# A change to a kernel

A Trainium2 kernel in Tile. Each change is traced through the code before it is run; then its result is given, and at the end why.

## The inputs

From the reference program:

~~~python
D_MODEL = 1024
BATCH = 1
SEQ = 512
DEPTH = 1
GRID_W = 64
CTX_LEN = 256
EPS = 1e-6
N_MOD = 6
HG_HEADS = 8
HG_DK = 128
HG_DV = 128
HG_WIDTH = HG_HEADS * HG_DK
HG_CHUNK = 32
CONV_WIDTH = D_MODEL
CONV_K = 3
N_HEADS = 16
N_KV_HEADS = 4
HEAD_DIM = 64
GQA_GROUP = N_HEADS // N_KV_HEADS
ATTN_WIDTH = N_HEADS * HEAD_DIM
KV_WIDTH = N_KV_HEADS * HEAD_DIM
Q_BLOCK = 128
ROPE_THETA = 10000.0
ATTN_SCALE = HEAD_DIM ** -0.5
N_BRANCHES = 3
IN_SPLITS = (HG_WIDTH,) * 5 + (CONV_WIDTH,) * 3 + (ATTN_WIDTH, KV_WIDTH, KV_WIDTH) + (D_MODEL,) * N_BRANCHES
IN_WIDTH = 5 * HG_WIDTH + 3 * CONV_WIDTH + ATTN_WIDTH + 2 * KV_WIDTH + N_BRANCHES * D_MODEL
N_EXPERTS = 16
EXPERT_FF = 1024
CAPACITY_FACTOR = 2
DEPTH_2 = 2
N_MIXERS = 2
N_LAYERS_A = (DEPTH_2 + 1) // 2
N_LAYERS_B = DEPTH_2 // 2
MLA_HEADS = 8
QK_NOPE = 128
QK_ROPE = 64
V_DIM = 128
Q_LORA = 384
KV_LORA = 256
SWA_HEADS = 16
SWA_KV_HEADS = 4
SWA_HEAD_DIM = 64
WINDOW = 128
D_FF = 4 * D_MODEL
BLOCK_Q = 128
def setup_inputs(seed=0):
    out = dict(first_inputs(seed))
    for name, value in second_inputs(seed + 1).items():
        if name != "x":
            out[name + "_2"] = value
    return out
def setup_inputs(seed=0):
    import zlib
    import numpy as np
    out = dict(_drawn_inputs(seed))
    spreads = {}
    factors = {'ctx': 6.885,
     'c_ctx': 2.835,
     'norm2_g': 2.966,
     'hg_norm_g': 4.711,
     'q_norm_g': 8.0,
     'k_norm_g': 8.0,
     'g_mix_2': 6.463,
     'mla_g_q_2': 8.0,
     'mla_g_kv_2': 8.0,
     'swa_b_qkv_2': 8.0,
     'swa_sinks_2': 145.909,
     'swa_b_o_2': 31.294}
    for name, (base, spread) in spreads.items():
        noise = np.random.default_rng([zlib.crc32(name.encode()), seed]).standard_normal(out[name].shape)
        drawn = base * np.exp(spread * noise) if base else spread * noise
        out[name] = jnp.asarray(drawn.astype(out[name].dtype))
    for name, factor in factors.items():
        out[name] = (out[name] * factor).astype(out[name].dtype)
    return out
~~~

## The kernel

This version passes the check below. Parts that the changes do not touch are left out, as marked.

~~~python
from contextlib import ExitStack
from itertools import islice
import numpy as np
import concourse.bass as bass
import concourse.tile as tile
from concourse import mybir
from concourse._compat import with_exitstack
F32 = mybir.dt.float32
F32R = mybir.dt.float32r
I32 = mybir.dt.int32
U8 = mybir.dt.uint8
AF = mybir.ActivationFunctionType
OP = mybir.AluOpType
AX = mybir.AxisListType
PSUM = bass.MemoryType.PSUM
D = 1024
S = 512
CTX = 256
ALL, HALVES = slice(0, S), (slice(0, S // 2), slice(S // 2, S))
KT = 8
# ... lines 21 to 27 stand in the diff
    f = np.float32
    rows = S // 64
    row = np.repeat(np.arange(rows), 64).astype(f)
    col = np.tile(np.arange(64), rows).astype(f)
    inv = np.power(f(10000.0), -np.arange(0, 32, 2, dtype=f) / f(32)).astype(f)
    ang = np.concatenate([row[:, None] * inv, col[:, None] * inv], axis=-1).astype(f)
    p = np.arange(128)
    pair = (p % 64) // 2
    rope = np.stack([np.cos(ang.astype(np.float64)).astype(f)[:, pair].T,
                     np.sin(ang.astype(np.float64)).astype(f)[:, pair].T], axis=1)
    perm = np.zeros((128, 2, 128), f)
    for m in range(128):
        perm[m ^ 1, 0, m] = -1.0 if m % 2 == 0 else 1.0
        perm[m ^ 32, 1, m] = -1.0 if (m % 64) < 32 else 1.0
    sel = np.zeros((128, 128), f)
    for q in range(128):
        sel[q, q % 32] = 1.0
    dist = 128 + p[:, None] - np.arange(256)[None, :]
    dist = np.where((dist >= 0) & (dist < 128), dist, 1e32).astype(f)
    inv2 = np.power(f(10000.0), -np.arange(32, dtype=f) / f(32)).astype(f)
    s = np.arange(32)
    masks = [(((s[:, None] // m) ^ (s[None, :] // m)) == 1) for m in (16, 8, 4, 2, 1)]
    masks = np.concatenate([np.tile(x, (4, 1)) for x in masks], axis=1).astype(f)
    eye = np.tile(np.eye(32, dtype=f), (4, 1))
    big = np.concatenate([sel, eye, inv2[p % 32][:, None], (p % 64 + 1)[:, None], perm.reshape(128, -1),
                          dist, rope.reshape(128, -1)], axis=1).astype(f)
    return np.ascontiguousarray(big), np.ascontiguousarray(masks)
N_FEW = 128 + 32 + 2
N_BIG = N_FEW + 256 + 256
class Flow:
    def __init__(self, k, raw_bufs=3, part_bufs=3):
        self.k = k
        self.plan = []
        self.pos = self.loaded = self.parted = 0
        self.nraw, self.nparts, self.bufs = raw_bufs, part_bufs, part_bufs
        self.raw, self.parts = {}, {}
        self.engines = ("act", "dve")
    def add(self, key, w, pieces, rows=None):
        self.plan.append((key, w, pieces, rows))
    def load(self):
        nc, k = self.k.nc, self.k
        _, w, pieces, rows = self.plan[self.loaded]
        r0, r1 = rows or (0, w.shape[0])
        kt = (r1 - r0) // 128
        t = k.p_raw.tile([128, kt, 128], F32, tag="raw", name="raw", bufs=self.nraw)
        o = 0
        for c0, n in pieces:
            nc.sync.dma_start(t[:, :, o:o + n], w[r0:r1, c0:c0 + n].rearrange("(k p) f -> p k f", p=128))
            o += n
        assert o == 128
        self.raw[self.loaded] = t
        self.loaded += 1
    def part(self, pool=None):
        k = self.k
        pool, bufs = (pool, 1) if pool else (k.p_raw, self.bufs)
# ... lines 83 to 93 left out
        self.parts[self.parted] = (hi, lo)
        self.parted += 1
    def fill(self, parts=True):
        n, there = len(self.plan), self.loaded
        more = True
        while more:
            more = False
            if self.parted < self.loaded and (self.parted < there or self.parted <= self.pos):
                if len(self.parts) < (self.nparts if parts is True else parts):
                    self.part()
                    more = True
            if self.loaded < n and self.loaded - self.parted < self.nraw:
                self.load()
                more = True
# ... lines 108 to 114 left out
class Kernel:
    def __init__(self, ctx, tc, I, out):
        self.ctx, self.tc, self.nc, self.I, self.out = ctx, tc, tc.nc, I, out
        nc = self.nc
        ctx.enter_context(tc.manual_schedule())
        self.pc = ctx.enter_context(tc.tile_pool(name="const", bufs=1))
# ... lines 121 to 152 left out
    def turn_bank(self):
        return self.p_turn.tile([128, S], F32, tag="tr", name="tr", bufs=2)
    def pool(self, es, name, bufs=1, **kw):
        return es.enter_context(self.tc.tile_pool(name=name, bufs=bufs, reuse_waits="tile", **kw))
    def pad(self, pool, n):
        pool.tile([128, n // 4], F32, name="pad")
    def ps(self, n=S, name="mm"):
# ... lines 160 to 168 left out
    def first_constants(self, pin):
# ... lines 170 to 172 left out
        self.ident = self.pc.tile([128, 128], F32, name="ident")
        self.ts(self.ident, jp, 0.0, None, OP.is_equal)
# ... lines 175 to 209 left out
        nc, I = self.nc, self.I
# ... lines 211 to 225 left out
    def vectors(self, pin, name, items):
# ... lines 227 to 239 left out
        def turn():
            ps = self.ps(128, "vt")
            nc.tensor.transpose(ps, st, self.ident)
# ... lines 243 to 247 left out
    def condition_vectors(self, pin):
        I = self.I
        self.v = {}
        return self.vectors(pin, "vec0", [("c", I["c"][0], 1), ("c_ctx", I["c_ctx"], 1), ("c_2", I["c_2"][0], 1)])
    def first_vectors(self, pin):
        I = self.I
# ... lines 254 to 257 left out
        I, pin = self.I, self.p_first
# ... lines 259 to 272 left out
    def first_mods(self, pool, bufs):
        w = self.I["ada_w"][0]
        loads, held = [], []
        def load():
            k = len(loads)
            if k < KT:
                t = pool.tile([128, KT, 2, 128], F32, tag="modw", name="modw", bufs=bufs)
                for q in range(2):
                    c = slice(q * D + k * 128, q * D + k * 128 + 128)
                    self.nc.sync.dma_start(t[:, :, q], w[:, c].rearrange("(k p) f -> p k f", p=128))
                loads.append(t)
        def products(k):
            t, ps = loads[k], self.ps(256, "mod")
# ... lines 286 to 291 left out
        def sums(k):
            sb, ps = held.pop(0), self.ps(256, "mod")
# ... lines 294 to 297 left out
        return load, products, sums
    def mod_load(self, pool, tag, bufs, queue):
# ... lines 300 to 302 left out
        queue.dma_start(t, w[:, j * 128:j * 128 + 256].rearrange("(k p) f -> p k f", p=128))
        return i, j, t
    def modulate(self, pool, n, bufs, bank, cuts=1, late=2):
        held, ready, left, now = [], [], [n], []
        def more():
            if left[0] and len(ready) < bufs:
                left[0] -= 1
                ready.append(self.mod_load(pool, "modw", bufs, self.nc.sync))
        def finish():
            i, j, c, s = held.pop(0)
            ps = bank()
            for q in range(2):
                self.mm(ps[:, q * 128:(q + 1) * 128], s[:, q * 128:(q + 1) * 128], self.mean[D])
            self.stt(self.mods[i][:, j:j + 2, c:c + 1], ps.rearrange("p (q c) -> p q c", c=128)[:, 0:2, 0:1],
                     -2.0 * D, self.mod_bias[i][:, j:j + 2, None], OP.mult, OP.add)
        def products(i, j, t, k0, k1, sb):
            c = 2 if i else 0
            for k in range(k0, k1):
                w, x = t[:, k, :], self.cs[:, k, c:c + 1]
                if k:
                    self.stt(sb, w, x, sb, OP.mult, OP.add)
                else:
                    self.ts(sb, w, x, None, OP.mult)
            if k1 == KT:
                held.append((i, j, c, sb))
        def take():
            if now:
                a, *rest = now.pop()
                b = a + KT // cuts
                products(*rest[:3], a, b, rest[3])
                if b < KT:
                    now.append((b, *rest))
                return
            if held and (len(held) == late or not ready and not left[0]):
                finish()
            more()
            if ready:
                sb = pool.tile([128, 256], F32, tag="modsum", name="modsum", bufs=late)
                now.append((0, *ready.pop(0), sb))
                if bufs > 1:
                    take()
        for _ in range(bufs - 1):
            more()
        return take
# ... lines 347 to 350 left out
    def rstd(self, pool, ps, n=S, tag="rstd", bufs=2):
# ... lines 352 to 354 left out
    def rstd_in(self, y, t, ps, eps=None):
        col, eps = (self.eps2, EPS * EPS) if eps else (self.eps, EPS)
        self.act(y, ps, AF.Ln, scale=-2.0, bias=col)
# ... lines 358 to 362 left out
    def tokens_in(self, pool):
        nc, I = self.nc, self.I
        self.xt = []
        for t in range(6):
            x = pool.tile([128, D], F32, name=f"xt{t}")
            src = I["x"][0, t * 128:(t + 1) * 128, :] if t < 4 else I["ctx"][0, (t - 4) * 128:(t - 3) * 128, :]
            nc.sync.dma_start(x, src)
            self.xt.append(x)
    def tokens_norm(self, pool):
# ... lines 372 to 374 left out
        def squares(t):
            a, b = self.xt[t:t + 2]
# ... lines 377 to 380 left out
        def scale(t):
            a, b = self.xt[t:t + 2]
# ... lines 383 to 397 left out
    def tokens_turned(self, k, pool, P):
        nc = self.nc
        x = pool.tile([128, S + CTX], F32, tag="xn", name="xn", bufs=2)
        for t0, n, e in ((0, S, "act"), (4, CTX, "dve")):
            ps = P["tr"].tile([128, S], F32, tag="tr", name="tr")[:, 0:n]
            for t in range(n // 128):
                nc.tensor.transpose(ps[:, t * 128:(t + 1) * 128], self.xt[t0 + t][:, k * 128:(k + 1) * 128], self.ident)
            self.copy(x[:, t0 * 128:t0 * 128 + n], ps, e)
        return x
    def split(self, pool, src, n=S, tag="h", bufs=None, e=("act", "pool")):
# ... lines 408 to 410 left out
        self.copy(hi, src, e[0])
        self.tt(lo, src, hi.bitcast(F32), OP.subtract, e[1])
# ... lines 413 to 428 left out
    def start(self, ph, phc, pin, P):
        nc, f = self.nc, self.flow
        vec0 = self.condition_vectors(pin)
        bufs = 4
        load, mod_products, mod_sums = self.first_mods(pin, bufs)
        self.first_constants(pin)
        self.tokens_in(pin)
        load()
        self.first_tables()
        vec1 = self.first_vectors(pin)
        for _ in range(3):
            f.load()
            load()
# ... lines 442 to 453 left out
        slabs, done = [], [0, 0, 0]
        def products(end):
            for i, (hi, lo) in enumerate(slabs):
                for k in range(done[i], end):
# ... lines 458 to 461 left out
                done[i] = end
        for k in range(KT):
# ... lines 464 to 467 left out
            if k + 1 < KT:
                load()
# ... lines 470 to 475 left out
            elif k == 4:
                for _ in range(3):
                    f.load()
# ... lines 479 to 490 left out
    def more(self):
# ... lines 492 to 511 left out
        ps = self.ps(S, key[0])
# ... lines 513 to 536 left out
            pp = p.tile([128, 2, S], F32, tag=f"P{d}", name="P", bufs=2)
# ... lines 538 to 558 left out
        ps = self.product(("u6", j), self.h)
# ... lines 560 to 565 left out
        ps = self.product(("q", j), self.h)
# ... lines 567 to 573 left out
        ps = self.product(("u7", j), self.h)
# ... lines 575 to 587 left out
        ps = self.product(("g", j), self.h)
# ... lines 589 to 604 left out
        ps = self.product(("u5", j), self.h)
# ... lines 606 to 613 left out
    def transposed(self, src, dst, n, e="act"):
        for a in range(0, n, 4):
            b = min(n, a + 4)
            ps = self.ps(S, "tr") if a else self.turn_bank()
            for i in range(a, b):
                self.nc.tensor.transpose(ps[:, (i - a) * 128:(i - a + 1) * 128], src[:, i * 128:(i + 1) * 128],
                                         self.ident)
# ... lines 621 to 667 left out
            s = ss[d] = p.tile([128, 4, C], F32, tag=f"S{d}", name="S", bufs=1)
# ... lines 669 to 765 left out
    def mixers(self, P):
        a = self.pd.tile([8, 128, S], F32, name="a_dram")
        b = self.pd.tile([8, 128, S], F32, name="b_dram")
        with ExitStack() as es:
            P["p"] = self.pool(es, "hgrn")
            cores, st = [], None
            for j in range(10):
# ... lines 773 to 788 left out
                if j == 1:
                    self.more()
# ... lines 791 to 793 left out
    def kv_plan(self):
# ... lines 795 to 797 left out
        for j in range(EARLY):
            self.flow.add(("gate", 1, j), w, [(10752 + j * 128, 128)])
# ... lines 800 to 823 left out
    def attn_kv(self, P):
# ... lines 825 to 828 left out
        self.gates = {i: self.pd.tile([n, 128, S], F32, name=f"gates{i}") for i, n in ((1, EARLY), (2, 8))}
# ... lines 830 to 885 left out
        for j in range(EARLY):
            ps = self.product(("gate", 1, j), self.h)
            yield
            t = p.tile([128, S], F32, tag="ag", name="gate", bufs=1)
# ... lines 890 to 899 left out
    def attn_keys(self, pk):
# ... lines 901 to 906 left out
        def load(i):
            x = new("k_raw")
            for s in range(2):
                for o in range(2):
                    nc.scalar.dma_start(x[64 * o:64 * o + 64, s], self.k_dram[i, 64 * s:64 * s + 64])
            raw.append(x)
# ... lines 913 to 920 left out
        def values():
# ... lines 922 to 925 left out
        return lambda: load(0), parts, lambda: load(1), values
    def attn_order(self):
        return [("gate", 2, 0), ("gate", 2, 1), ("aq", 2), ("aq", 3), ("gate", 2, 2), ("aq", 4), ("gate", 2, 3),
                ("aq", 5), ("gate", 2, 4), ("aq", 6), ("aq", 7), *(("gate", 2, j) for j in range(5, 8))]
# ... lines 930 to 933 left out
    def attn_products(self, P, keys, then):
        for key in keys:
            hi, lo = self.flow.next(key)
            other = key in (("aq", 1), ("gate", 2, 1))
# ... lines 938 to 953 left out
        ps = P["tr"].tile([128, S], F32, tag="tr", name="q_st")
# ... lines 955 to 960 left out
        ps = P["tr"].tile([128, S], F32, tag="tr", name="q_rot")
        self.rotate(raw, ps, 0, self.rope_cos, self.rope_sin, p.tile([128, S], F32, tag="rot", name="rot", bufs=1))
# ... lines 963 to 966 left out
    def attn_heads(self, p, P, qs, extra, out):
# ... lines 968 to 988 left out
        def turn(i, b):
# ... lines 990 to 993 left out
            for c in range(4):
                s, kt = divmod(4 * b + c, 6)
                nc.tensor.transpose(ps[:, c * 128:(c + 1) * 128], probs[i, s][0][:, kt * 128:(kt + 1) * 128],
                                    self.ident)
            self.copy(flat[:, b * S:(b + 1) * S], ps, "dve" if b == 1 else "act")
        def values(i):
# ... lines 1000 to 1011 left out
        for i in range(35):
# ... lines 1013 to 1027 left out
            if i >= 3:
                values(i - 3)
        return c
    def attention(self, pout):
        nc = self.nc
        with ExitStack() as es:
            p = self.pool(es, "attn")
            P = self.banks(es, 1, sc=2, tr=2, o=1)
            nc.scalar.preload_act_table_set(EXP_LN)
            self.flow.engines = ("act", "pool")
            qs = [{} for _ in range(8)]
            live = []
            def then(key, ps):
                kind, *_, j = key
                if kind == "gate":
                    t = p.tile([128, S], F32, tag="gate", name="gate", bufs=1)
                    self.act(t, ps, AF.Copy)
                    nc.sync.dma_start(self.gates[2][j], t)
                else:
                    live.append(self.attn_q(j, ps, p, P, qs[j]))
                    next(live[-1])
            first = self.attn_products(P, [("aq", 0), ("aq", 1)], then)
            more = self.attn_products(P, self.attn_order(), then)
            def extra(i, at):
                next(more, None)
                if at == 2:
                    for g in live[-2:]:
                        next(g, None)
            def steps(g, n):
                for _ in range(n):
                    next(g, None)
            steps(first, 10)
            steps(live[0], 2)
            steps(first, 4)
            steps(more, 2)
            steps(live[1], 1)
            steps(more, 1)
            steps(live[0], 1)
            steps(more, 2)
            steps(live[1], 1)
            steps(more, 2)
            steps(live[0], 2)
            steps(more, 6)
            steps(live[1], 1)
            steps(more, 1)
            return self.attn_heads(p, P, qs, extra, pout)
    def merge_plan(self, i):
        I = self.I
        wp = I[("w_proj_a", "w_proj_b", "w_proj_c")[i]][0]
        gate = lambda j: self.flow.add(("gate", i, j), I["w_in"][0], [(9728 + i * 1024 + j * 128, 128)])
# ... lines 1078 to 1085 stand in the diff
        return [*range(EARLY, 8), *range(EARLY)] if i == 1 else range(8)
    def merge(self, i, parts, y, p, work={}, done=None, take=None):
        s = {}
        stored = [j for j in self.merge_order(i) if i and j < self.gates[i].shape[0]]
        loads = iter(stored)
        def gate(j, ps=None):
            s[j] = p.tile([128, S], F32, tag="sg", name="sg", bufs=2 if i == 2 else 3)
            self.act(s[j], ps or self.product(("gate", i, j), self.h), AF.Sigmoid)
        def load():
# ... lines 1095 to 1101 stand in the diff
        for j, ps in zip(early, first):
            gate(j, ps)
        load()
        if i == 2:
            load()
        for n, j in enumerate(self.merge_order(i)):
            if j in stored:
# ... lines 1109 to 1115 stand in the diff
                self.tt(y[j], s[j], ps, OP.mult)
            else:
                self.tt(s[j], s[j], ps, OP.mult)
                self.tt(y[j], y[j], s[j], OP.add)
            s.pop(j)
            if n in work:
                work[n]()
            if n or i == 2:
# ... lines 1124 to 1130 stand in the diff
            x = p.tile([128, S], F32, tag="ld", name="ld", bufs=8)
            self.nc.scalar.dma_start(x, src[k])
            out.append(x)
    def branch_parts(self, src, pool):
        hi, lo = [], []
        for k in range(8):
            a, b = self.split(pool, src[k], tag=f"br{k}", e=("act", "dve"))
            hi.append(a)
            lo.append(b)
        return hi, lo
# ... lines 1141 to 1171 stand in the diff
                first = ps
                take()
                continue
            if j > 1:
                take()
            if j == 1:
                turn(0)
                turn(1)
                done(0, first)
            if j < 7:
                turn(j + 1)
            done(j, ps)
            if j == 1:
                take()
    def norm(self, bank, weights=None):
        weights = weights or [(lambda k: self.ones32, self.mean[D])]
        part = [bank() for _ in weights]
        held, sums = {}, {}
        new = lambda name: self.pn.tile([128, S], F32, tag="nx", name=name, bufs=5)
        def add(k, c):
            for i, (w, _) in enumerate(weights):
                g = 32 * ((k + 2 * i) % 4)
                self.mm(part[i][g:g + 32, c], w(k), held[k][:, c], k < 4, k >= 4 or k == 3)
        def tile(k, c=ALL):
            if k in (2, 4, 6):
                for i in [i for i in held if i < k]:
                    add(i, ALL)
                    held.pop(i)
            if k == KT - 1:
                add(KT - 2, c)
                if c != HALVES[1]:
                    squares(c)
            else:
                square(k, c)
        def square(k, c):
            if k not in held:
                held[k] = new("nsq")
            self.act(held[k][:, c], self.x[k][:, c], AF.Square)
        def squares(c):
            sums[c.start] = [new("npart") for _ in part]
            for i, (ps, x) in enumerate(zip(part, sums[c.start])):
                self.act(x[:, c], ps[:, c], AF.Copy)
                if i == 0:
                    square(KT - 1, c)
        def total(c=ALL):
# ... lines 1217 to 1219 left out
            tot = [bank()[:, c] for _ in weights]
# ... lines 1221 to 1230 left out
    def halves(self, total, gain):
        c = HALVES[0]
        y = self.norm_rstd(next(total(c))[0])
        early = [self.scaled(k, c, gain, y) for k in range(2)]
# ... lines 1235 to 1240 left out
        return [(c, y, early), (HALVES[1], other(), [])]
# ... lines 1242 to 1245 left out
    def first_products(self, ph, gain, shift, ys, keys, banks=()):
        parts = self.h = tuple([ph.tile([128, S], F32R, name=f"h{k}{n}") for k in range(KT)] for n in "hl")
        slabs = [self.flow.next(k, False) for k in keys]
        outs = [self.ps(S, k[0]) for k in keys[len(banks):]] + list(banks)
        def split(k, c, x):
# ... lines 1251 to 1260 left out
        after = None
        for n, (c, y, early) in enumerate(ys):
            y, xs = (after if n else y), list(early)
            for k in range(KT):
                while len(xs) < min(k + 2, KT):
                    xs.append(self.scaled(len(xs), c, gain, y))
                split(k, c, xs[k])
# ... lines 1268 to 1275 left out
    def loads_ahead(self, early):
        I = self.I
        n = sum(EXPERT_BUFS)
        buffers = iter([(early, "ew", EXPERT_BUFS[0])] * EXPERT_BUFS[0])
        def more_buffers(pools, last):
            nonlocal buffers, once
            left, once = list(buffers), last
            order = [(p, "ew", m) for p, m in zip((early, *pools), EXPERT_BUFS) for _ in range(m)]
# ... lines 1284 to 1287 left out
        def send():
            nonlocal sent
            sent += 1
            for pr, m, k in islice(plan, 1):
                pool, tag, bufs = next(buffers)
                t = pool.tile([128, 2, 1024], F32, tag=tag, name="ew", bufs=bufs)
                src = I[m][0, 2 * pr:2 * pr + 2]
                if (pr, m) == (7, "w_down"):
                    t = t.rearrange("p e (k f) -> p e k f", k=4)
                    q, h = divmod(k, 2)
                    for e in range(2):
                        self.nc.sync.dma_start(t[:, e], src[e, h * S:(h + 1) * S, q * 256:(q + 1) * 256].rearrange(
                            "(k r) f -> r k f", k=4))
                else:
                    self.nc.sync.dma_start(t, src[:, k * 128:(k + 1) * 128, :].rearrange("e r f -> r e f"))
# ... lines 1303 to 1310 left out
    def router(self, pool):
        nc, I, p = self.nc, self.I, self.pxs
# ... lines 1313 to 1333 left out
        def turn(k):
            ps = self.P["tr"].tile([128, 4, 128], F32, tag="tr", name="tok_t")
            for t in range(4):
                nc.tensor.transpose(ps[:, t, :], self.x[k][:, t * 128:(t + 1) * 128], self.ident)
            for i in range(2):
                self.copy(tok[i][:, :, k * 128:(k + 1) * 128], ps[:, 2 * i:2 * i + 2], "act" if k % 2 else "dve")
        def tile(k):
            if k == 1:
                weights()
            if k and k % 2 == 0:
                add(k - 2, k - 1)
                turn(k - 2)
                turn(k - 1)
            held[k] = self.pn.tile([128, S], F32, tag="nx", name="rsq", bufs=5)
            self.act(held[k], self.x[k], AF.Square)
# ... lines 1349 to 1381 left out
    def route(self, p, ph, gain, shift, bias, tok, sums, score, send):
# ... lines 1383 to 1391 left out
        for i, e in enumerate(("act", "dve")):
            at = self.ps(S // 2, "affT")
            for t in range(2):
                nc.tensor.transpose(at[0:16, t * 128:(t + 1) * 128], aff[:, 2 * i + t, :], self.ident)
            self.copy(affT[:, i * 256:(i + 1) * 256], at[0:16], e)
        parts = []
# ... lines 1398 to 1417 left out
        for t in range(4):
            nc.tensor.transpose(sl[:, t, :], slot[:, t * 128:(t + 1) * 128], self.ident[32:48, 32:48])
# ... lines 1420 to 1442 left out
    def place_slots(self, p, pr):
        nc = self.nc
        pick = self.pn.tile([128, S], F32, tag="nx", name="pick", bufs=5)[:, 0:128]
        for r in (0, 32):
            nc.vector.tensor_copy(pick[r:r + 16].rearrange("p (a b) -> p a b", b=64),
                                  self.ident[r:r + 16, r + 2 * pr:r + 2 * pr + 2, None].to_broadcast([16, 2, 64]))
        ps = self.ps(S, "sl_rep")
# ... lines 1450 to 1452 left out
        ps = self.ps(S, "af_rep")
# ... lines 1454 to 1456 left out
        nc.vector.scalar_tensor_tensor(junk, ps, 1.0, hot.bitcast(F32), op0=OP.mult, op1=OP.mult, accum_out=w)
        return hot, w
    def experts(self, turns, ew, gain, shift, bias, tok, sums, score):
        nc = self.nc
        mods = self.mods[0]
        send, take = self.send_load, self.take_load
        with ew as es:
# ... lines 1464 to 1493 left out
            for pr in range(8):
# ... lines 1495 to 1519 left out
                for b in range(2):
                    ps = self.ps(S, "hidT")
                    for i in range(4):
                        c = (4 * b + i) * 128
                        nc.tensor.transpose(ps[:, i * 128:(i + 1) * 128], hid[:, c:c + 128], self.ident)
# ... lines 1525 to 1546 left out
            bank = [P["gu"].tile([128, 2, S], F32, tag="gu", name="gu") for _ in range(2)]
            bank = [bank[i][:, q, :] for q in range(2) for i in range(2)]
            stat, total = self.norm(lambda: bank.pop(0), weights)
# ... lines 1550 to 1552 left out
            def down(q, h):
# ... lines 1554 to 1558 left out
            def split(q):
# ... lines 1560 to 1573 left out
            for q in range(4):
                down(q, 0)
                if q:
                    add(q - 1)
                if self.flow.loaded < self.flow.nraw:
                    self.flow.load()
                down(q, 1)
                split(q)
# ... lines 1582 to 1590 left out
    def two_weights(self):
# ... lines 1592 to 1598 left out
        last = self.pt.tile([128, 128], F32, name="g2_128")
        self.pad(self.pt, 128)
        self.ts(last, self.mean[D], t[:, KT - 1:KT], None, OP.mult)
        return [(lambda k: w[:, k, :], last), (lambda k: self.ones32, self.mean[D])]
# ... lines 1603 to 1607 left out
    def mla_plan(self):
        I, f = self.I, self.flow
# ... lines 1610 to 1615 left out
        for h in range(8):
            for name in self.mla_order(h):
                src, *c = {"kn": (ukv, (h * 256, 128)), "vn": (ukv, (h * 256 + 128, 128)), "qn": (uq, (h * 192, 128)),
                           "qr": (uq, (h * 192 + 128, 64), (h * 192 + 320, 64))}[name]
                f.add((name, h), src, c)
        for j in range(8):
            f.add(("mo", j), I["mla_w_o_2"][0], [(j * 128, 128)])
    def mla_order(self, h):
        return ("kn", "vn", "qr", "qn") if h == 0 else ("kn", "qn", "vn") if h % 2 else ("qr", "kn", "qn", "vn")
    def load_positions(self):
        src = self.I["positions_2"]
        self.positions = self.pt.tile([128, S], I32, tag="sin2", name="posi")
        self.nc.scalar.dma_start(self.positions, bass.AP(tensor=src.tensor, offset=src.offset, ap=[[0, 128], [1, S]]))
    def position_tables(self):
        nc = self.nc
        new = lambda name: self.pn.tile([128, S], F32, tag="nx", name=name, bufs=5)
        pi = self.positions
        ang = new("ang")
        nc.vector.tensor_copy(ang, pi)
        self.ts(ang, ang, self.invf, None, OP.mult)
        tau = 2.0 * np.pi
        c1 = 6.28125
        c2 = float(np.float32(tau - c1))
        c3 = float(tau - c1 - c2)
        big = 12582912.0
        out = []
        for name, quarter in (("cos2", 0.25), ("sin2", 0.0)):
            n = new("turns")
            r = self.pt.tile([128, S], F32, tag=name, name=name)
            self.ts(n, ang, float(1.0 / tau), quarter, OP.mult, OP.add)
            self.ts(n, n, big, None, OP.add)
            self.ts(n, n, -big, None, OP.add)
            self.stt(r, n, -c1, ang, OP.mult, OP.add)
            self.stt(r, n, -c2, r, OP.mult, OP.add)
            self.stt(r, n, -c3, r, OP.mult, OP.add)
            if quarter:
                self.ts(r, r, float(np.pi / 2), None, OP.add)
            self.ts(r, r, 3.1415925, -3.1415925, OP.min, OP.max)
            self.act(r, r, AF.Sin)
            out.append(r)
        return out
    def mla(self, gain, y12, y1):
        mods = self.mods[1]
        with ExitStack() as es:
            with ExitStack() as e1:
                pk = self.pool(e1, "mla_keep")
                e2 = e1.enter_context(ExitStack())
                ph, p = self.pool(e2, "mla_h"), self.pool(e2, "mla_in")
                P = self.banks(es, 3, sc=2, o=1)
# ... lines 1665 to 1672 stand in the diff
                def extra(s):
                    nonlocal y1
                    if s == 1:
                        y1 = y1()
                    if 3 <= s < 3 + KT:
                        k = s - 3
                        self.stt(self.x[k], self.x[k], g[:, k:k + 1], y1, OP.mult, OP.mult)
                parts, begun = self.mla_heads(p, P, kr, cq, ckv, cos, sin, po, extra)
            self.flow.engines = ("act", "dve")
            with ExitStack() as e1:
                bank = lambda: P["o"].tile([128, S], F32, tag="o", name="mod")
                take = self.modulate(self.pool(e1, "modw"), MODS["latent"], 4, bank)
                stat, total = self.norm(self.turn_bank)
                def done(j, ps, c=ALL):
                    x = self.x[j][:, c]
                    self.stt(x, ps, mods[:, 16 + j, 2:3], x, OP.mult, OP.add)
                    stat(j, c)
                return self.all_rest("mo", parts, begun, done, total, lambda: self.ff_gain(0), take)
    def latents(self, pair, p, pk, P, cos, sin, modulate):
        raw, sq, st, out = {}, {}, {}, []
        def take(key, ps):
            raw[key] = p.tile([128, S], F32, name="lat_%s%d" % key)
            self.act(raw[key], ps, AF.Copy)
            sq[key] = p.tile([128, S], F32, tag="lsq", name="lsq", bufs=3)
            self.act(sq[key], ps, AF.Square)
        def stat(name, i, n):
            if i == 0:
                st[name] = P["sc"].tile([128, S], F32, tag="sc", name="lst")
            self.mm(st[name], self.mean[n * 128], sq.pop((name, i)), i == 0, i == n - 1)
        def parts(name, n, between=lambda: None):
            y = self.rstd(p, st.pop(name), tag="lrstd", bufs=1)
            between()
            gain = self.v["g_q" if name == "dq" else "g_kv"]
            out = ([], [])
            for c in range(n):
                x = raw[name, c]
                self.stt(x, x, gain[:, c:c + 1], y, OP.mult, OP.mult)
                a, b = self.split(pk, x, tag=f"{name}{c}", e=("act", "dve"))
                out[0].append(a)
                out[1].append(b)
            return out
        def lin(key):
            ps = self.ps()
            self.lin(self.flow.next(key), [(ps, *self.h)])
            return ps
        take(("dkv", 0), pair[0])
# ... lines 1719 to 1724 stand in the diff
        ckv = parts("dkv", 2)
        modulate()
        stat("dq", 0, 3)
        ps = lin(("dq", 2))
        stat("dq", 1, 3)
        take(("dq", 2), ps)
        modulate()
        (hi, lo), ps = self.flow.next(("kr", 0)), self.ps()
        for i in range(KT):
            self.mm(ps, hi[:, i, :], self.h[0][i], i == 0, False)
            self.mm(ps, hi[:, i, :], self.h[1][i], False, False)
            self.mm(ps, lo[:, i, :], self.h[0][i], False, i == KT - 1)
            if i == 3:
                stat("dq", 2, 3)
        x = pk.tile([128, S], F32, name="kr")
        def between():
            self.act(x, ps, AF.Copy)
            self.flow.fill()
        modulate()
        cq = parts("dq", 3, between)
        modulate()
        t = pk.tile([128, S], F32, name="kr_rot")
        def keys():
            self.rotate(x, self.turn_bank(), 1, cos, sin, t)
            return self.split(pk, x, tag="kr", e=("act", "dve"))
        return ckv, cq, keys
    def mla_in(self, h, p, P, cq, ckv, cos, sin, st, last):
        x = at = None
        if h % 2:
            st["qr"] = last["qr"]
        def product(name, src, e="act"):
            ps = self.ps()
            self.lin(self.flow.next((name, h)), [(ps, *src)])
            n = {"qr": 1, "vn": 1}.get(name, 2)
            x = p.tile([128, S], F32, tag=name, name=name, bufs=n)
            if name[0] == "q":
                self.act(x, ps, AF.Copy, scale=float(192 ** -0.5))
            else:
                self.copy(x, ps, e)
            return x
        for i, name in enumerate(self.mla_order(h)):
            if name == "vn":
                v = product("vn", ckv, "dve")
# ... lines 1768 to 1771 left out
            if x is not None:
                if i == at + 1:
                    t = p.tile([128, S], F32, tag="rot", name="rot", bufs=1)
                    self.rotate(x, self.turn_bank(), 1, cos, sin, t)
# ... lines 1776 to 1788 left out
    def mla_heads(self, p, P, kr, cq, ckv, cos, sin, po, extra):
        nc = self.nc
        st = [{} for _ in range(8)]
        probs, turned, outs, parts, live = {}, {}, [], ([], []), []
# ... lines 1793 to 1811 left out
        def turn(s):
# ... lines 1813 to 1816 left out
            ps = self.turn_bank()
            for k in range(i + 1):
                nc.tensor.transpose(ps[:, k * 128:(k + 1) * 128], e[:, k * 128:(k + 1) * 128], self.ident)
            self.copy(turned[h][:, 0:i + 1, i * 128:(i + 1) * 128],
                      ps[:, 0:(i + 1) * 128].rearrange("p (a b) -> p a b", b=128), "act")
        def values(h):
# ... lines 1823 to 1844 left out
        for s in range(35):
# ... lines 1846 to 1858 left out
            if s >= 6 and s % 4 == 2:
                values((s - 6) // 4)
# ... lines 1861 to 1878 left out
    def lin_part(self, slab, ps, parts, i, c=ALL):
# ... lines 1880 to 1883 left out
    def all_rest(self, name, parts, held, done, total, gain, take=lambda: None):
        f, two = self.flow, []
        for j in range(KT):
            if j < 6:
# ... lines 1888 to 1892 left out
                done(j, ps)
# ... lines 1894 to 1896 left out
        for c in HALVES:
            for j, slab in two:
# ... lines 1899 to 1908 left out
                done(j, ps, c)
# ... lines 1910 to 1921 left out
    def swa(self, gain, ys):
        nc = self.nc
        mods = self.mods[2]
        with ExitStack() as es:
            with ExitStack() as e1:
                pk, ph, p = self.pool(e1, "swa_keep"), self.pool(e1, "swa_h"), self.pool(e1, "swa")
                sink = pk.tile([128, 16], F32, name="sink")
                src = self.I["swa_sinks_2"]
                nc.sync.dma_start(sink, bass.AP(tensor=src.tensor, offset=src.offset, ap=[[0, 128], [1, 16]]))
# ... lines 1931 to 1940 left out
            with ExitStack() as e1:
                p = self.pool(e1, "swa_out")
                stat, total = self.norm(self.turn_bank)
                bo = self.v["b_o"]
                def done(j, ps, c=ALL):
# ... lines 1946 to 1950 left out
                return self.all_rest("so", parts, begun, done, total, lambda: self.ff_gain(1))
    def swa_keys(self, first, pk, P):
# ... lines 1953 to 1958 left out
        for c, ps in enumerate(first):
            take(ps, 8 + c)
        ps = self.ps()
# ... lines 1962 to 1966 left out
        def last():
            self.transposed(x[3], vt[:, :, 128:256], 4)
        self.swa_last = last
# ... lines 1970 to 1972 left out
        ps = self.ps()
# ... lines 1974 to 1982 left out
        self.act(x, ps, AF.Identity, scale=0.125, bias=bq[:, j:j + 1])
# ... lines 1984 to 1987 left out
    def swa_heads(self, p, P, bq, kd, vt, sink, po):
        nc = self.nc
        st = [{} for _ in range(8)]
        probs, turned, o, parts, live, slope = {}, {}, {}, ([], []), [], {}
# ... lines 1992 to 2023 left out
        def turn(i):
# ... lines 2025 to 2027 left out
            ps = self.turn_bank().rearrange("p (s k q) -> p s k q", s=2, k=2)
            for s in range(2):
                for k in range(2 - n, 2):
                    nc.tensor.transpose(ps[:, s, k, :], e[:, s, k * 128:(k + 1) * 128], self.ident)
            self.copy(w[:, :, 2 - n:, :], ps[:, :, 2 - n:, :], "act")
        def values(i):
# ... lines 2034 to 2061 left out
        for i in range(36):
# ... lines 2063 to 2072 left out
            if i >= 4:
                values(i - 4)
# ... lines 2075 to 2082 left out
        I, f = self.I, self.flow
# ... lines 2084 to 2092 left out
    def ff(self, l, gain, ys):
        mods = self.mods[1 + l]
        with ExitStack() as es:
            p = self.pool(es, "ff")
            eh = es.enter_context(ExitStack())
            ph = self.pool(eh, "ff_h", side="right")
            P = self.banks(es, 4, mod=1)
            take = lambda: None
            self.flow.engines = ("act", "dve")
            if not l:
                bank = lambda: P["mod"].tile([128, S], F32, tag="mod", name="mod")
                take = self.modulate(p, MODS["ff"], 2, bank, 2)
            first = self.first_products(ph, gain, mods[:, 24:32, 2], ys, [("f1", l, 0, i) for i in range(3)])
            for half in range(2):
                parts = ([], [])
                def keep(ps):
# ... lines 2109 to 2112 left out
                    a, b = self.split(p, r, tag=f"u{i}", bufs=1, e=("act", "dve"))
# ... lines 2114 to 2134 left out
                if half:
                    eh.close()
                    tile, total = self.result(es) if l else self.norm(self.turn_bank)
# ... lines 2138 to 2168 left out
    def result(self, es):
        nc = self.nc
        p = self.pool(es, "result")
        src = self.I["g_final_2"]
        g = p.tile([128, D], F32, name="g_row")
        nc.scalar.dma_start(g, bass.AP(tensor=src.tensor, offset=src.offset, ap=[[0, 128], [1, D]]))
# ... lines 2175 to 2179 left out
        def turn(k, tokens):
            c = slice(k * 128, (k + 1) * 128)
            ps = self.turn_bank().rearrange("p (a b) -> p a b", b=128)
            a, b = tokens.start, tokens.stop
            for t in range(a, b):
                nc.tensor.transpose(ps[:, t, :], self.x[k][:, t * 128:(t + 1) * 128], self.ident)
# ... lines 2186 to 2188 left out
        def tile(k, c=ALL):
            if held:
                turn(held.pop(), slice(0, 4))
            if k < KT - 1:
                held.append(k)
        def total(c):
            a, b = c.start // 128, c.stop // 128
            turn(KT - 1, slice(a, b))
            v, y, t, s = (m[:, a:b, i] for i in range(4))
            nc.vector.tensor_reduce(m[:, a:b, 3:4], ss[:, a:b], axis=AX.X, op=OP.add)
            self.ts(v, s, 1.0 / D, EPS, OP.mult, OP.add)
            self.act(y, v, AF.Ln)
            self.act(y, y, AF.Exp, scale=-0.5)
            self.tt(t, y, y, OP.mult)
            self.stt(t, t, -0.5, v, OP.mult, OP.mult)
            self.stt(y, t, 1.5, y, OP.add, OP.mult)
            for i in range(a, b):
                if i % 2:
                    self.act(rows[:, i, :], rows[:, i, :], AF.Copy, scale=m[:, i, 1:2])
                else:
                    self.ts(rows[:, i, :], rows[:, i, :], m[:, i, 1:2], None, OP.mult)
                (nc.scalar if i % 2 else nc.sync).dma_start(self.out[0, i * 128:(i + 1) * 128, :], rows[:, i, :])
        return tile, total
    def run(self):
        tc = self.tc
        self.pd = self.ctx.enter_context(tc.tile_pool(name="dram", bufs=1, space=bass.MemoryType.DRAM))
        with ExitStack() as e1:
            eh = e1.enter_context(ExitStack())
            self.p_first = self.pool(eh, "first", side="right")
            self.open_flow(e1, self.plan_1)
            ph = self.pool(eh, "h1", side="right")
            with ExitStack() as ec:
                phc = self.pool(ec, "hc", side="right")
                P = self.banks(ec, 2, z=1, tr=2, g=2)
                self.p_turn = P["tr"]
                with ExitStack() as e2:
                    self.start(ph, phc, self.pool(e2, "in"), P)
                a, b = self.mixers(P)
            py = self.pool(eh, "y", side="right")
            ek = e1.enter_context(ExitStack())
            pk = self.pool(ek, "keys")
            y = [py.tile([128, S], F32, name=f"y{j}") for j in range(8)]
            with ExitStack() as e2:
                pl, pm, p = self.pool(e2, "ld"), self.pool(e2, "branch"), self.pool(e2, "merge")
                P = self.banks(e2, 4, mod=1)
                bank = lambda: P["mod"].tile([128, S], F32, tag="mod", name="mod")
                take = self.modulate(p, MODS["merge"], 2, bank)
                ta, tb = [], []
# ... lines 2237 to 2249 stand in the diff
                    x.append(z)
            with ExitStack() as e2:
# ... lines 2252 to 2259 stand in the diff
            e5 = self.ctx.enter_context(ExitStack())
            self.pxs = self.pool(e5, "xs", side="right")
            ew = ExitStack()
            with ExitStack() as e2:
                P = self.P = self.banks(e2, 3, st=2, tr=2, mod=1)
                p = self.pool(e2, "modw")
                tile, routed = self.router(p)
                bank = lambda: P["mod"].tile([128, S], F32, tag="mod", name="mod")
                take = self.modulate(p, MODS["out"], 2, bank)
                self.loads_ahead(self.pool(ew, "ew0", side="right"))
                self.mixer_out(parts, p, tile, take)
                self.pad(self.px, 160)
                routed = routed()
        e4 = self.ctx.enter_context(ExitStack())
        ys = self.experts(e4, ew, *routed)
        e5.close()
        self.p_turn = self.ctx.enter_context(tc.tile_pool(name="ps_turn", bufs=2, space=PSUM, reuse_waits="tile"))
        y = self.mla(*ys)
        e4.close()
        y = self.ff(0, *y)
        y = self.swa(*y)
        self.ff(1, *y)
    def plan_1(self):
        for j in range(8):
            self.mixer_plan(j)
        self.kv_plan()
        self.merge_plan(1)
        self.merge_plan(0)
        self.attn_plan()
        self.merge_plan(2)
        self.out_plan()
    def plan_2(self):
        for l in range(2):
            (self.swa_plan if l else self.mla_plan)()
            self.ff_plan(l)
@with_exitstack
def kernel_body(ctx: ExitStack, tc: tile.TileContext, I, out):
    Kernel(ctx, tc, I, out).run()
_INS = ['x', 'c', 'ctx', 'c_ctx', 'ada_w', 'ada_b', 'norm1_g', 'norm2_g', 'w_in', 'hg_norm_g', 'conv_w',
        'q_norm_g', 'k_norm_g', 'w_proj_a', 'w_proj_b', 'w_proj_c', 'w_out', 'router_w', 'w_gate', 'w_up',
        'w_down', 'final_norm_g', 'c_2', 'positions_2', 'w_ada_2', 'b_ada_2', 'g_mix_2', 'g_mlp_2',
        'mla_w_dq_2', 'mla_g_q_2', 'mla_w_uq_2', 'mla_w_dkv_2', 'mla_g_kv_2', 'mla_w_ukv_2', 'mla_w_o_2',
        'swa_w_qkv_2', 'swa_b_qkv_2', 'swa_sinks_2', 'swa_w_o_2', 'swa_b_o_2', 'w_ff1_2', 'w_ff2_2',
# ... lines 2303 to 2326 left out
~~~

## The check

Each version is built for the chip and then run in the instruction-level simulator with its race detector on. The run must end, and the outputs must be finite and agree with the reference within bounds. A version can fail by a data race, a semaphore race, a deadlock, NaN or inf, wrong values, a read of memory that it has not written, or a refusal by the build. The simulator fills memory that was never written with NaN and refuses most reads of bytes that still belong to an earlier tile. Tile gives a tile its slot at its first write; tiles of one tag take their slots in the order in which the code first writes them, while other ready work may be reordered; a deadlock over slots is found when the kernel is built.

## Change 1, to the kernel above

~~~diff
--- before.py
+++ after.py
@@ -21,7 +21,7 @@
 EPS = 1e-6
 NEG = -1e30
 EARLY = 6
-MODS = {"merge": 19, "last": 2, "out": 6, "down": 3, "latent": 6, "ff": 28}
+MODS = {"merge": 18, "last": 2, "out": 6, "down": 4, "latent": 6, "ff": 28}
 EXPERT_BUFS = 6, 4
 EXP_LN = "natural_log_exp_and_others"
 def shape_constants():
@@ -1078,8 +1078,11 @@
         if i == 1:
             for j in range(EARLY, 8):
                 gate(j)
+        if i == 0:
+            gate(0)
+            gate(1)
         for j in self.merge_order(i):
-            if i == 0:
+            if i == 0 and j > 1:
                 gate(j)
             self.flow.add(("proj", i, j), wp, [(j * 128, 128)])
     def merge_order(self, i):
@@ -1095,7 +1098,7 @@
             for j in islice(loads, 1):
                 s[j] = p.tile([128, S], F32, tag="sg", name="sg", bufs=2 if i == 2 else 3)
                 self.nc.sync.dma_start(s[j], self.gates[i][j])
-        early = (range(1), range(EARLY, 8), ())[i]
+        early = (range(2), range(EARLY, 8), ())[i]
         first = [self.product(("gate", i, j), self.h) for j in early[:1]]
         parts = parts()
         first += [self.product(("gate", i, j), self.h) for j in early[1:]]
@@ -1109,7 +1112,7 @@
                 self.act(s[j], s[j], AF.Sigmoid)
             elif j not in early:
                 gate(j)
-                if take and n % 4:
+                if take:
                     take()
             ps = self.product(("proj", i, j), parts)
             if i == 1:
@@ -1124,7 +1127,7 @@
                 load()
             if done:
                 done(y[j])
-            if take and not (i == 1 and n == 3 or i == 2 and n % 2):
+            if take and not (i == 1 and n in (1, 3)):
                 take()
     def loaded(self, src, p, out, n=8):
         for k in range(len(out), len(out) + n):
@@ -1141,31 +1144,31 @@
     def out_plan(self):
         for j in range(8):
             self.flow.add(("out", j), self.I["w_out"][0], [(j * 128, 128)])
+    def input_loads(self, pool):
+        src = self.I["x"][0].rearrange("(t p) f -> p t f", p=128)
+        self.xt = {}
+        def load(j, queue):
+            self.xt[j] = pool.tile([128, 4, 128], F32, tag="xt", name="xt", bufs=4)
+            getattr(self.nc, queue).dma_start(self.xt[j], src[:, :, j * 128:(j + 1) * 128])
+        self.load_x = load
     def mixer_out(self, parts, p, tile, take):
         nc = self.nc
         self.x = []
-        src = self.I["x"][0].rearrange("(t p) f -> p t f", p=128)
-        xt = []
-        def load(j):
-            xt.append(p.tile([128, 4, 128], F32, tag="xt", name="xt", bufs=4))
-            nc.sync.dma_start(xt[j], src[:, :, j * 128:(j + 1) * 128])
         def turn(j):
             ps = self.ps()
             for t in range(4):
-                nc.tensor.transpose(ps[:, t * 128:(t + 1) * 128], xt[j][:, t, :], self.ident)
+                nc.tensor.transpose(ps[:, t * 128:(t + 1) * 128], self.xt[j][:, t, :], self.ident)
             x = self.px.tile([128, S], F32, name=f"res{j}")
             self.act(x, ps, AF.Copy)
             self.x.append(x)
         def done(j, ps):
             self.stt(self.x[j], ps, self.mods[0][:, 16 + j, 0:1], self.x[j], OP.mult, OP.add)
             tile(j)
-        for j in range(3):
-            load(j)
         for j in range(8):
             ps = self.ps()
             self.lin(self.flow.next(("out", j)), [(ps, *parts)])
-            if j + 3 < 8:
-                load(j + 3)
+            if j + 4 < 8:
+                self.load_x(j + 4, "sync")
             if j >= KT - EXPERT_BUFS[0]:
                 self.send_load()
             if j == 0:
@@ -1665,8 +1668,7 @@
                 g = self.v["final_norm_g"]
                 pair = self.first_products(ph, gain, mods[:, 0:8, 2], [(ALL, y12, [])], [("dkv", 0), ("dkv", 1)])
                 cos, sin = self.turns
-                bank = lambda: P["o"].tile([128, S], F32, tag="o", name="mod")
-                take = self.modulate(p, MODS["down"], 3, bank)
+                take = self.modulate(p, MODS["down"], 3, self.turn_bank)
                 ckv, cq, kr = self.latents(pair, p, pk, P, cos, sin, take)
                 e2.close()
                 po, p = self.pool(es, "mla_o", side="right"), self.pool(e1, "mla")
@@ -1719,6 +1721,7 @@
         take(("dkv", 1), pair[1])
         stat("dkv", 0, 2)
         stat("dkv", 1, 2)
+        modulate()
         take(("dq", 0), lin(("dq", 0)))
         modulate()
         take(("dq", 1), lin(("dq", 1)))
@@ -2237,13 +2240,14 @@
                 self.loaded(b, pl, tb)
                 load, parts, second, values = self.attn_keys(pk)
                 more = lambda: self.loaded(a, pl, ta, 2)
-                self.merge(1, lambda: self.branch_parts(tb, pm), y, p,
-                           {0: load, 1: more, 2: more, 3: parts, 4: more, 5: more, 6: second}, take=take)
-                self.merge(0, lambda: self.branch_parts(ta, pm), y, p, {1: parts, 3: values}, take=take)
+                self.merge(1, lambda: self.branch_parts(tb, pm), y, p, {n: more for n in (0, 2, 4, 6)}, take=take)
+                self.merge(0, lambda: self.branch_parts(ta, pm), y, p,
+                           {0: load, 2: parts, 3: second, 5: parts, 6: values}, take=take)
             c = self.attention(self.pool(eh, "c", side="right"))
             self.flow.engines = ("act", "dve")
             ek.close()
             pw = self.pool(e1, "wout")
+            self.input_loads(self.pool(e1, "input"))
             parts = ([], [])
             def split(y):
                 for x, z in zip(parts, self.split(pw, y, tag=f"y{len(parts[0])}", e=("act", "dve"))):
@@ -2252,8 +2256,9 @@
                 p = self.pool(e2, "merge")
                 P = self.banks(e2, 4, mod=1)
                 bank = lambda: P["mod"].tile([128, S], F32, tag="mod", name="mod")
-                take = self.modulate(p, MODS["last"], 2, bank)
-                self.merge(2, lambda: self.branch_parts(c, p), y, p, done=split, take=take)
+                take = self.modulate(p, MODS["last"], 1, bank)
+                self.merge(2, lambda: self.branch_parts(c, p), y, p,
+                           {n: lambda j=n - 2: self.load_x(j, "sync") for n in range(2, 6)}, done=split, take=take)
             eh.close()
             self.px = self.pool(self.ctx, "resid", side="right")
             self.pn = self.pool(self.ctx, "norm", side="right")
~~~

### Trace

1. The hunks in order.
 - `MODS`: merge 19 to 18, down 3 to 4.
 - `merge_plan`: for `i == 0`, both gate slabs 0 and 1 precede the projections.
 - `merge`: `early` for `i == 0` is `range(2)`; the gate branch takes always; the end-of-trip take skips n in (1, 3) for `i == 1` and skips nothing for `i == 2`.
 - `input_loads` is new: tag `xt`, 4 slots of 2048 B, in pool "input". `mixer_out` reads `self.xt` and prefetches j + 4 instead of j + 3.
 - `mla`: the "down" bank is `self.turn_bank` (PSUM tag `tr`, 2 slots) instead of `P["o"]`.
 - `latents`: one more `modulate()`.
 - `run`: the work dictionaries move; "last" has `bufs` 1; merge 2 issues `load_x` 0..3.

2. Do the modulation counts still cover all units? The old sum is 19+2+6+3+6+28 = 64, and the new one 18+2+6+4+6+28 = 64. With `bufs` 2, `late` 2 and `cuts` 1, n units need n + 2 takes, since the last two `finish()` calls each need one. Merge 1 has `early` 6 and 7 and the rest stored, so it gives only end takes: 8 - 2 = 6. Merge 0 gates j = 2..7 with 6 takes, plus 8 end takes: 14. The total is 20 = 18 + 2. Exact.

3. "last" with `bufs` 1 and n = 2: the recursive `take()` is skipped. Take 1 loads unit one; take 2 forms its products; take 3 has held 1 and `left[0]` 1, so it loads unit two; take 4 forms products; take 5 finishes because `len(held) == late`; take 6 finishes because nothing is left. Merge 2 gives 8 takes, and the last two do nothing. The single `modw` slot is rewritten at take 3, after take 2 emitted its readers.

4. "down" needs 4 + 2 = 6 takes. The calls in `latents` are the new one before `dq0`, one after it, one after `ckv`, one after `dq2`, one before `cq` and one after it: 6.

5. Is any mod column read before it is finished? Up to `mla`, 18+2+6 = 26 units are done, against 27 earlier. The first model's remaining 32 columns are 16 units, if units run in column order (the lines of `mod_load` that choose i and j are left out). Then `mods[1][:, 0:16]`, for shift and gain, is units 17 to 24. Its columns 16:24 (units 25 to 28) are read by `done` after `latents`, where 30 are finished. Under that order the drop is harmless.

6. Slab order in merge 0. The plan reads gate 0, gate 1, proj 0, proj 1, gate 2, proj 2, up to gate 7, proj 7. The code takes `early[:1]` (gate 0), splits, gate 1, then proj 0, proj 1, gate 2, proj 2. These agree. `sg` has 3 slots there: s[0] and s[1] are live, s[2] is third, and s[3] reuses s[0] after its last read. Two gate banks of four are held before `gate(j, ps)` drains them, as merge 1 also holds two.

7. Work dictionaries. `more` runs at n = 0, 2, 4, 6, giving 4 × 2 = 8 tiles in `ta`, which merge 0's `branch_parts` reads afterwards. The `ld` slots they reuse were read by `branch_parts(tb)` before the loop. The key steps stay in sequence: load(0), parts, load(1), parts, values, at n = 0, 2, 3, 5, 6, all within merge 0's 8 trips. The bodies of `parts` and `values` are left out; their relative order is unchanged.

8. `lambda j=n - 2` binds at each comprehension step, so n = 2..5 load `xt` 0..3. `load_x` exists, since `input_loads` runs before the merge. The `self.xt` list of `tokens_in` is replaced long after `start` has used it.

9. Space in merge 2: `input` adds 4 × 2048 = 8192 B per partition, and the single `modw` slot saves [8, 256] × 4 = 8192 B. The net is zero. In the out stage the same 8192 B moves from the "modw" pool to "input". "input" sits on `e1` above `wout` and below each `e2` pool, so closing stays last-in first-out.

10. Can the prefetch distance of 4 over 4 slots lock up? At j = 0, `self.load_x(j + 4, "sync")` writes xt[4], which takes slot 0. Its reader `turn(0)` is emitted only at j = 1. The load therefore blocks the sync queue until the four PE transposes of `turn(0)` have run. The question is whether anything before those transposes needs a DMA queued behind it.

11. PE work before `turn(0)` is lin(out, 0) and lin(out, 1). The raw load of out 1 is emitted by the `fill` under `next(("out", 0))` at the latest: `fill` runs until `loaded - parted` reaches 3, with out 0 already parted, so out 1 to 3 are loaded. That call precedes `load_x(4)` in the same trip. The split of out 1 on ACT and DVE thus needs no blocked DMA.

12. Other work ahead of it: the take at j = 0 pops the `modw` tile preloaded by `for _ in range(bufs - 1)`, so DVE does not stall on the second load, which is behind. A part in the j = 1 `fill` requires `self.parted < there`, that is, loads from earlier calls. `send_load` starts at j = 2. For PSUM, out 0, out 1 and `turn(0)` fill the three `mm` banks, so `turn(0)` waits for no evacuation by a later instruction. No cycle forms.

13. At j = 1, load 5 needs slot 1, freed by `turn(1)` in that trip. `turn(1)` needs a bank, freed by the ACT copy of `turn(0)`; ACT's work ahead of that is the part of step 12. At j = 2 load 6 needs slot 2, read by `turn(2)` at j = 1; at j = 3 load 7 needs slot 3, read by `turn(3)` at j = 2. The older distance of 3 also emitted load 4 ahead of `turn(0)`, at j = 1, so a load waiting on a later-coded reader is a form already built; steps 11 and 12 carry the extra trip.

14. `turn_bank` in "down": `P` is mm 3, sc 2, o 1, plus tr 2, making 8 banks. `finish` writes two single-matmul column ranges and a VectorE `stt` reads them. The Trainium skill's PSUM page says a `first_mm` clears bits, not data, over the bank, so the second matmul leaves the first result readable. `keys` uses the same tag only when called later.

15. Weighing: the riskiest new access is xt[4]'s write at j = 0, ahead of its slot's reader. It is closed by `self.flow.next(("out", j))` coming before `load_x` and filling three slabs ahead. Every count balances and space is neutral. The forecast is that the version passes, with residual doubt over the slot wait.

Verdict before the run: it passes the check (chance of passing: 84 in 100).

### Result

The version passed the check. It also gave the right result on a Trainium2 chip.

## Why change 1 passed

A near version read memory that it had not written, or went out of bounds:

~~~text
RuntimeError: Attempt to read data for sbuf tensor mods1_175 (id: 38) accessed memory that's uninitialized
~~~

From that version to this one:

~~~diff
--- before.py
+++ after.py
@@ -1113,5 +1113,5 @@
             elif j not in early:
                 gate(j)
-                if take and n % 4:
+                if take:
                     take()
             ps = self.product(("proj", i, j), parts)
~~~

The rule comes from the code: with `bufs` 2, `late` 2 and `cuts` 1, as in merge, take t forms the products of unit t and finishes unit t-2, so n units need n + 2 calls. `MODS["merge"]` is 18, so 20 are needed.

Merge 1 has no fresh gate in its loop and gives 8 - 2 = 6 end takes. Merge 0 gives 8 end takes. With `if take:` the gate branch adds one for each of n = 2..7, which is 6: 6 + 8 + 6 = 20, exact.

The near version's `if take and n % 4:` skips n = 4, leaving 19. Unit 17 is finished, while unit 18 stays in `held`. Its `finish()`, the only write of that column pair into `self.mods[i]`, never runs, and `modulate` is called anew for "last". The later read meets the gap: "sbuf tensor mods1_175 ... uninitialized". That unit 18 is the missing pair follows from the count and from the one line that differs; that it lies in `mods1` rests on the message, which names only the tensor, since the body of `mod_load` that picks i and j is left out.

The kernel before the change had the same `n % 4` line but 19 units and `early` of `range(1)`: 7 + 8 + 6 = 21 = 19 + 2. The count protected it. On a chip the near version was not run; it would read whatever bytes lay there.

The trace in hindsight. Step 2 decided it: 6 + 14 = 20 = 18 + 2, which is the very sum the near version misses by one.

One step leaves out a clause. Step 12 says "requires `self.parted < there`"; the code goes on `or self.parted <= self.pos`, so in general a part may also take a slab loaded in the same call, though not in the j = 1 `fill`, where `self.parted` is already past `self.pos`.

The doubt over `xt` slots is settled for the build and the chip run: no deadlock. Step 5 rested on the left-out unit order; the near message, naming mods1, fits unit 18 lying in 17 to 24. Steps 7 and 11 leaned on left-out bodies of `parts`, `values` and `next`.

To carry over. When a change moves the calls that drive a delayed pipeline such as `modulate`, run the loops and count the calls exactly against what the units need (units plus `late` where one call takes a whole unit, as in merge; more where it does not, as with `bufs` 1 in step 3); one call short leaves the last unit's output unwritten.
